# A change to a kernel

A Trainium2 kernel in Tile for eight cores. Each change is traced through the code before it is run; then its result is given, and at the end why.

## The inputs

From the reference program:

~~~python
D_MODEL = 1024
BATCH = 1
SEQ = 512
DEPTH = 2
DEC_BATCH = 1
DEC_SEQ = 512
PAST_LEN = 128
HEAD_DIM = 64
GRID_W = 64
NA_HEADS = 4
NA_WIN_H = 8
NA_WIN_W = 16
SW_HEADS = 4
SW_KV_HEADS = 2
SW_HALF_WINDOW = 128
SW_BLOCK = 128
DIL_PAIRS = ((128, 1), (512, 4), (2048, 16))
DIL_HEADS_PER_GROUP = 2
DIL_HEADS = DIL_HEADS_PER_GROUP * len(DIL_PAIRS)
DIFF_HEADS = 4
DIFF_HALF = HEAD_DIM // 2
DIFF_Q_BLOCK = 128
T5_BUCKETS = 32
T5_MAX_DIST = 128
T5_B0 = 0
T5_C0 = T5_B0 + SW_HEADS
T5_D0 = T5_C0 + DIL_HEADS
T5_HEADS = T5_D0 + DIFF_HEADS
A_W = 3 * NA_HEADS * HEAD_DIM
B_W = (SW_HEADS + 2 * SW_KV_HEADS) * HEAD_DIM
C_W = 3 * DIL_HEADS * HEAD_DIM
D_W = 3 * DIFF_HEADS * HEAD_DIM
PROJ_WIDTH = A_W + B_W + C_W + D_W
SPLIT_POINTS = (A_W, A_W + B_W, A_W + B_W + C_W)
MIX_WIDTH = (NA_HEADS + SW_HEADS + DIL_HEADS + DIFF_HEADS) * HEAD_DIM
D_FF = 2816
RMS_EPS = 1e-6
NEG_INF = -1e30
kernel_name = 'hybrid_parallel_heads_bidir_encoder'
_drawn_inputs = setup_float32
def setup_float32(seed: int = 0) -> dict:
    key = jax.random.key(0)
    ks = jax.random.split(key, 24)
    D = D_MODEL
    def nrm(k, shape, scale):
        return jax.random.normal(k, shape, jnp.float32) * scale
    return {
        'x_prompt': nrm(ks[0], (BATCH, SEQ, D), 1.0),
        'x_sample': nrm(ks[1], (DEC_BATCH, DEC_SEQ, D), 1.0),
        'c_prompt': nrm(ks[2], (BATCH, D), 1.0),
        'c_sample': nrm(ks[3], (DEC_BATCH, D), 1.0),
        'norm_attn_g': 1.0 + nrm(ks[4], (DEPTH, D), 0.05),
        'norm_ffn_g': 1.0 + nrm(ks[5], (DEPTH, D), 0.05),
        'w_ada': nrm(ks[6], (DEPTH, D, 6 * D), 0.5 * D ** -0.5),
        'b_ada': nrm(ks[7], (DEPTH, 6 * D), 0.02),
        'w_in': nrm(ks[8], (DEPTH, D, PROJ_WIDTH), D ** -0.5),
        'qkn_a': 1.0 + nrm(ks[9], (DEPTH, 2, HEAD_DIM), 0.05),
        'qkn_b': 1.0 + nrm(ks[10], (DEPTH, 2, HEAD_DIM), 0.05),
        'qkn_c': 1.0 + nrm(ks[11], (DEPTH, 2, HEAD_DIM), 0.05),
        'qkn_d': 1.0 + nrm(ks[12], (DEPTH, 2, DIFF_HALF), 0.05),
        'rpb_a': nrm(ks[13], (DEPTH, NA_HEADS, 2 * NA_WIN_H - 1, 2 * NA_WIN_W - 1), 0.1),
        'sink_b': nrm(ks[14], (DEPTH, SW_HEADS), 0.5),
        't5_table': nrm(ks[15], (T5_BUCKETS, T5_HEADS), 0.1),
        'lam_d': nrm(ks[16], (DEPTH, 4, DIFF_HALF), 0.1),
        'subln_d': 1.0 + nrm(ks[17], (DEPTH, HEAD_DIM), 0.05),
        'w_out': nrm(ks[18], (DEPTH, MIX_WIDTH, D), MIX_WIDTH ** -0.5),
        'w_up': nrm(ks[19], (DEPTH, D, 2 * D_FF), D ** -0.5),
        'conv_w': nrm(ks[20], (DEPTH, 3, 2 * D_FF), 0.3) + jnp.array([0.0, 1.0, 0.0], jnp.float32)[None, :, None],
        'conv_b': nrm(ks[21], (DEPTH, 2 * D_FF), 0.02),
        'w_down': nrm(ks[22], (DEPTH, D_FF, D), D_FF ** -0.5),
    }
def setup_float32(seed=0):
    import zlib
    import numpy as np
    out = dict(_drawn_inputs(seed))
    spreads = {}
    factors = {'norm_attn_g': 8.0,
     'qkn_a': 8.0,
     'qkn_b': 8.0,
     'qkn_c': 8.0,
     'qkn_d': 8.0,
     'rpb_a': 8.0,
     'sink_b': 8.0,
     't5_table': 8.0,
     'lam_d': 8.0,
     'subln_d': 7.085,
     'conv_b': 6.144}
    for name, (base, spread) in spreads.items():
        noise = np.random.default_rng([zlib.crc32(name.encode()), seed]).standard_normal(out[name].shape)
        drawn = base * np.exp(spread * noise) if base else spread * noise
        out[name] = __import__('jax').numpy.asarray(drawn.astype(out[name].dtype))
    for name, factor in factors.items():
        out[name] = (out[name] * factor).astype(out[name].dtype)
    return out
def setup_inputs():
    return {k: jnp.asarray(v).astype(jnp.bfloat16) for k, v in setup_float32(0).items()}
~~~

## The kernel

This version passes the check below. Parts that the changes do not touch are left out, as marked.

~~~python
import math
import numpy as np
import ml_dtypes
from concourse import bass, mybir
from concourse.libnrt import PhysicalAddress, logical_to_physical_core_id
from concourse.replica_groups import get_dma_mask_from_physical
F32 = mybir.dt.float32
F16 = mybir.dt.float16
I32 = mybir.dt.int32
BF = mybir.dt.bfloat16
ACT = mybir.ActivationFunctionType
ALU = mybir.AluOpType
AX = mybir.AxisListType
NARM = 512
NEG = -1e30
EPS = 1e-6
T5_THRESH = (1, 2, 3, 4, 5, 6, 7, 8, 12, 16, 23, 32, 46, 64, 91)
def input_shard_spec():
    return {}
def t5_bucket(rel):
    n = abs(int(rel))
    b = sum(1 for t in T5_THRESH if n >= t)
    return b + (16 if rel > 0 else 0)
# ... lines 24 to 95 left out
def send(cc, sem, src, slot):
    for arm in cc.tc.SwitchCoreId([mybir.EngineType.Pool], n=NARM):
        j, rt = routes(arm)
        cc.remote_dma_fused([
            bass.RemoteDMATransfer(
                dma_engine_mask=m, srcs=[src(jj)],
                dsts=[bass.Dst(slot(j), rid=pa.rid, pnc=pa.pnc, write_sem=sem.sem)])
            for jj, pa, m in rt])
def collective(tc, outs, sems):
    return tc.collective(replica_groups=[list(range(8))], alternate_barrier_sems=True, shared_outs=outs, sems=sems)
def kernel(tc, ins, outs):
# ... lines 107 to 113 left out
    V, S, G, T = nc.vector, nc.scalar, nc.gpsimd, nc.tensor
    cn = consts_np()
    dr = {k: nc.inline_tensor(np.ascontiguousarray(v), name="k_" + k) for k, v in cn.items()}
    with contextlib.ExitStack() as st:
        sb = st.enter_context(tc.sbuf_pool(name="sb", bufs=1))
# ... lines 119 to 125 left out
        def mmt():
            return pmm.tile([128, 512], F32, name="mm")
        def ipt():
            return pip.tile([128, 512], F32, name="ip")
        crow = sb.tile([16, 128], BF, name="crow")
        for s, nm in enumerate(("c_prompt", "c_sample")):
            sy.dma_start(out=crow[8 * s:8 * s + 8, :], in_=ins[nm][0, :].rearrange("(k p) -> k p", p=128))
        ident = sb.tile([128, 128], F32, name="ident")
        S.dma_start(out=ident[:], in_=dr["ident"][:, :])
        grow = sb.tile([32, 128], BF, name="grow")
        S.dma_start(out=grow[0:16, :], in_=ins["norm_attn_g"][:, :].rearrange("l (k p) -> (l k) p", p=128))
        S.dma_start(out=grow[16:32, :], in_=ins["norm_ffn_g"][:, :].rearrange("l (k p) -> (l k) p", p=128))
        bada = sb.tile([1, 2, 768], BF, name="mr")
        wada = [None, None]
        def gated(bi, on):
            if on is not None:
                tc.add_manual_dep(bi.ins, on.ins.name, mybir.DependencyInfo(mybir.DependencyClass.Sync, mybir.DependencyReason.DATA),
                                  reason="the load stays behind the exchange")
        def load_ada(l, on=None):
            wada[l] = sb.tile([128, 8, 768], BF, name="wd")
            for hf in range(2):
                gated(sy.dma_start(out=wada[l][:, 4 * hf:4 * hf + 4, :],
                                   in_=ins["w_ada"][l, 512 * hf:512 * hf + 512, bass.ds(pid * 768, 768)].rearrange("(k p) n -> p k n", p=128)), on)
        xin = sb.tile([128, 2, 1024], BF, name="xn")
        for s, nm in enumerate(("x_prompt", "x_sample")):
            sy.dma_start(out=xin[:, s, :], in_=ins[nm][0, bass.ds(j * 128, 128), :].rearrange("(i c) d -> c i d", c=4))
        flag = sb.tile([128, 2], F32, name="flag")
        sy.dma_start(out=flag[:], in_=dr["flag"][bass.ds(pid, 1), :].broadcast_to([128, 2]))
        hsel = sb.tile([16, 640], BF, name="usAB")
# ... lines 155 to 157 left out
        selc = sb.tile([32, 8], F32, name="selc")
        sy.dma_start(out=selc[:], in_=dr["sel"][bass.ds(pid * 32, 32), :])
        wout = sb.tile([128, 9, 1024], BF, name="wout")
        W = {}
        HEADS = ((j * 64, 256), None, (2432 + j * 64, 256), (1280 + hh * 64, 384), (1408 + hh * 64, 384), (1536 + hh * 64, 384))
        def win_part(l, slots, on=None):
            for (t, h) in slots:
                if h == 1:
                    off = 768 + (j * 64 if t == 0 else 256 + 128 * (t - 1) + kv * 64)
                else:
                    off = HEADS[h][0] + HEADS[h][1] * t
                gated(sy.dma_start(out=W["in"][:, :, 6 * t + h, :],
                                   in_=ins["w_in"][l, :, bass.ds(off, 64)].rearrange("(k p) n -> p k n", p=128)), on)
        def new_win():
            W["in"] = sb.tile([128, 8, 18, 64], BF, name="win")
        def load_wout(l, on=None):
            w = ins["w_out"]
            for h, c0, c1, r in ((0, 0, 3, 0), (1, 0, 3, 256), (0, 1, 4, 896), (1, 1, 4, 512), (0, 2, 5, 640), (1, 2, 5, 768),
                                 (0, 6, 7, 128), (1, 6, 7, 384)):
                gated(sy.dma_start(out=wout[64 * h:64 * h + 64, c0:c1 + 1:c1 - c0, :],
                                   in_=w[l, r:r + 128, :].rearrange("(a p) n -> p a n", p=64)), on)
            gated(sy.dma_start(out=wout[:, 8, :], in_=w[l, 1024:1152, :]), on)
        def load_wup(l, on=None):
            w = ins["w_up"]
            wup = W["up"] = sb.tile([128, 8, 2, 640], BF, name="wup")
            wupm = W["upm"] = sb.tile([128, 8, 2, 64], BF, name="wupm")
            for h in range(2):
                gated(sy.dma_start(out=wup[:, :, h, :],
                                   in_=w[l, :, bass.ds(2816 * h + j * 704, 640)].rearrange("(k p) n -> p k n", p=128)), on)
            for h in range(2):
                gated(sy.dma_start(out=wupm[:, :, h, :],
                                   in_=w[l, :, bass.ds(2816 * h + j * 704 + 640, 64)].rearrange("(k p) n -> p k n", p=128)), on)
        def load_wd(l, on=None):
            w = ins["w_down"]
            wd = W["d"] = sb.tile([128, 6, 1024], BF, name="wd")
            gated(sy.dma_start(out=wd[:, 0:5, :], in_=w[l, bass.ds(704 * j, 640), :].rearrange("(c p) n -> p c n", p=128)), on)
            gated(sy.dma_start(out=wd[0:64, 5, :], in_=w[l, bass.ds(704 * j + 640, 64), :]), on)
        new_win()
        win_part(0, [(0, 2), (0, 3), (1, 2), (1, 3)] + [(2, h) for h in range(6)])
        oh = sb.tile([34, 1024], BF, name="uc")
        tT = sb.tile([16, 34], BF, name="tT")
# ... lines 199 to 202 left out
        ohc = sb.tile([34, 256], BF, name="ohc")
        S.dma_start(out=ohc[:], in_=dr["ohc"][:, :])
        s0 = sb.tile([128, 3, 3], F16, name="s0")
        b0 = sb.tile([38, 3, 2, 128], F16, name="b0")
        qrow = sb.tile([2, 2, 3, 128], BF, name="usD")
        amask = sb.tile([128, 64], BF, name="amask")
        lamr = sb.tile([128, 2, 4, 32], BF, name="lamr")
        sinkr = sb.tile([128, 2], BF, name="sinkr")
        subr = sb.tile([128, 2, 64], BF, name="subr")
        def load_small():
# ... lines 213 to 221 left out
            sy.dma_start(out=subr[:].rearrange("p a b -> p (a b)"),
                         in_=ins["subln_d"][:, :].rearrange("(o a) b -> o (a b)", o=1).broadcast_to([128, 128]))
            sy.dma_start(out=amask[:], in_=dr["amask"][:, :])
        load_small()
        scra = nc.dram_tensor("scr_a", (2, 128 * 1920), BF)
        biasA = sb.tile([128, 14, 64], BF, name="biasA")
        rpbt = sb.tile([128, 15, 31], BF, name="rr")
        def load_rpb(l):
            sy.dma_start(out=rpbt[:].rearrange("p a b -> p (a b)"),
                         in_=ins["rpb_a"][l, bass.ds(j, 1), :, :].rearrange("o a b -> o (a b)").broadcast_to([128, 465]))
        def build_bias_a(l):
            rr = rpbt
            rp = sb.tile([128, 15, 128], BF, name="rp")
            G.memset(rp[:], 0.0)
            G.tensor_copy(rp[0:64, 0:14, 112:128], rr[0:64, 1:15, 0:16])
            G.tensor_copy(rp[0:64, 1:15, 0:15], rr[0:64, 1:15, 16:31])
            G.tensor_copy(rp[64:128, 0:14, 48:79], rr[64:128, 0:14, :])
            sy.dma_start(out=scra[l, :].rearrange("(p f) -> p f", p=128), in_=rp[:].rearrange("p a b -> p (a b)"))
            for c in range(4):
                o = scra[l, 127 + 1919 * c:128 + 1919 * c]
                sy.dma_start(out=biasA[32 * c:32 * c + 32, :, :],
                             in_=bass.AP(tensor=o.tensor, offset=o.offset, ap=[[4 * 1919, 32], [128, 14], [1, 64]]))
        def mask_bias_a():
            G.tensor_tensor(biasA[:], biasA[:], amask[:].unsqueeze(1).broadcast_to([128, 14, 64]), ALU.add)
        wz = wk4.tile([128, 512], F16, name="P")
        V.memset(wz[:], 0.0)
        def warm(n, src, lhs):
            p = ipt()
            for _ in range(n):
                T.matmul(p[:], lhsT=lhs, rhs=src, start=True, stop=True)
        warm(5, wz[:], wz[:, 0:128])
        ident16 = sb.tile([128, 128], F16, name="ident16")
        V.tensor_copy(ident16[:], ident[:])
        one4 = sb.tile([1, 4], F16, name="one4")
        V.memset(one4[:, 0:2], 1.0)
        V.memset(one4[:, 2:4], 0.0)
        def colform(rows, n):
            r32 = wk.tile([n, 128], F32, name="cf%d" % n)
            V.tensor_copy(r32[:], rows)
            p = mmt()
            T.transpose(p[:, 0:n], r32[:], ident[0:n, 0:n])
            return p
        def rsqrt(y, m, shape, tag, eng=None):
            E = eng or V
            t = wk.tile(shape, F32, name="nt" + tag)
# ... lines 267 to 277 left out
        cp = colform(crow[:], 16)
        warm(10, wz[:], wz[:, 0:128])
        ct = sb.tile([128, 16], F32, name="ct")
        V.tensor_copy(ct[:], cp[:, 0:16])
        ce = sb.tile([128, 16], F32, name="ce")
# ... lines 283 to 286 left out
        sl = sb.tile([128, 8, 4], F16, name="sl")
# ... lines 288 to 290 left out
        gcol = sb.tile([128, 32], F32, name="gcol")
        p = colform(grow[:], 32)
        V.tensor_copy(gcol[:], p[:, 0:32])
        warm(12, wz[:], wz[:, 0:128])
        x = sb.tile([128, 1024], F32, name="x")
        def build_x():
            for hf in range(2):
                cs = slice(512 * hf, 512 * hf + 512)
                S.activation(x[:, cs], xin[:, 0, cs], ACT.Copy, scale=flag[:, 0:1])
                V.scalar_tensor_tensor(x[:, cs], xin[:, 1, cs], flag[:, 1:2], x[:, cs], ALU.mult, ALU.add)
        mall = [None, None]
        modc = [sb.tile([128, 4, 8], F32, name="modc%d" % l) for l in range(2)]
        gates = [[None, None], [None, None]]
        def ada(l):
            msb = sb.tile([4, 768], F32, name="hs")
# ... lines 306 to 309 left out
            for c0, cw, p in halves:
                T.matmul(p[0:4, 0:cw], lhsT=one4[:], rhs=bada[:, l, c0:c0 + cw], start=False, stop=True)
            S.copy(msb[:, 0:384], halves[0][2][0:4, 0:384])
            S.copy(msb[:, 384:768], halves[1][2][0:4, 0:384])
            ma = mall[l] = sb.tile([32, 768], F32, name="mall%d" % l)
            with collective(tc, [ma[:]], 1) as cc:
                (recv,) = cc.sems
                cc.remote_dma_broadcast_einops(ma[:], msb[:], remote_sem=recv, repeat="R p f -> S (R p) f")
                cc.wait_inc(recv, 16, acquire=[ma[:]])
        def build_mod(l):
            ma = mall[l]
            p = mmt()
            for o in range(6):
                T.matmul(p[:, 8 * o:8 * o + 8], lhsT=ma[:, 128 * o:128 * o + 128], rhs=selc[:], start=True, stop=True)
            pc = wk.tile([128, 8, 6], F32, name="pc")
            V.tensor_copy(pc[:], p[:, 0:48].rearrange("p (o r) -> p r o", o=6))
            pf = pc[:].rearrange("p r o -> p (r o)")
            for i, m in enumerate((0, 1, 3, 4)):
                if i % 2 == 0:
                    V.tensor_copy(modc[l][:, i, :], pf[:, 8 * m:8 * m + 8])
                else:
                    n = i // 2
                    V.scalar_tensor_tensor(modc[l][:, i, :], pf[:, 8 * m:8 * m + 8], 1.0,
                                           gcol[:, 16 * n + 8 * l:16 * n + 8 * l + 8], ALU.add, ALU.mult)
        def build_gates(l, which=((0, 2), (1, 5))):
            ma = mall[l]
            for n, m in which:
                g = sb.tile([128, 1024], F16, name="gate%d" % n)
                c = 0
                while c < 1024:
                    r, o = divmod(1024 * m + c, 768)
                    w = min(768 - o, 1024 - c, 512)
                    p = mmt()
                    T.matmul(p[:, 0:w], lhsT=selc[:, r:r + 1].broadcast_to([32, 128]), rhs=ma[:, o:o + w], start=True, stop=True)
                    S.copy(g[:, c:c + w], p[:, 0:w])
                    c += w
                gates[l][n] = g
        qcol = sb.tile([128, 3, 2], F32, name="qcol")
        nlam = sb.tile([128, 2], F32, name="nlam")
        subg = sb.tile([128, 2, 64], F32, name="subg")
        sink = sb.tile([128, 2], F32, name="sink")
        nsink = sb.tile([128, 2], F32, name="nsink")
        def setup_q():
            qpr = sb.tile([2, 3, 128], F32, name="usAB")
            V.tensor_tensor(qpr[:], qrow[:, 0], qrow[:, 1], ALU.mult)
            V.tensor_scalar(qpr[:], qpr[:], 0.125, None, ALU.mult)
            V.tensor_scalar(qpr[:, 2, 0:64], qpr[:, 2, 0:64], 8.0 / math.sqrt(32.0), None, ALU.mult)
            return qpr
        def setup_qcol(qpr):
            p = mmt()
            for t in range(3):
                T.transpose(p[:, 2 * t:2 * t + 2], qpr[:, t, :], ident[0:2, 0:2])
            V.tensor_copy(qcol[:].rearrange("p a b -> p (a b)"), p[:, 0:6])
        def setup_rest():
            lt = sb.tile([128, 2, 2, 32], F32, name="lt")
            lv = lamr[:].rearrange("p l (a b) e -> p l a b e", b=2)
            V.tensor_tensor(lt[:], lv[:, :, :, 0, :], lv[:, :, :, 1, :], ALU.mult)
            ls = sb.tile([128, 2, 2], F32, name="ls")
            V.tensor_reduce(ls[:], lt[:], AX.X, ALU.add)
            S.activation(ls[:], ls[:], ACT.Exp)
            V.tensor_tensor(nlam[:], ls[:, :, 1], ls[:, :, 0], ALU.subtract)
            for l in range(2):
                li = 0.8 - 0.6 * math.exp(-0.3 * l)
                V.tensor_scalar(nlam[:, l:l + 1], nlam[:, l:l + 1], -li, None, ALU.add)
                V.tensor_scalar(subg[:, l, :], subr[:, l, :], 1.0 - li, None, ALU.mult)
            V.tensor_copy(sink[:], sinkr[:])
            V.tensor_scalar(nsink[:], sink[:], -1.0, None, ALU.mult)
        bias = {}
        scr = nc.dram_tensor("scr_t5", (5, 128 * 1024), BF)
        t5b = sb.tile([34, 5, 128], BF, name="usC0")
        def bias_heads():
            for c0, w in ((0, 512), (512, 128)):
                p = ipt()
                T.matmul(p[0:34, 0:w], lhsT=tT[:], rhs=hsel[:, c0:c0 + w], start=True, stop=True)
                S.copy(t5b[:].rearrange("p a b -> p (a b)")[:, c0:c0 + w], p[0:34, 0:w])
        bvec = {}
        BT = ("B", "C0", "D", "C1", "C2")
        def bias_rows(i):
            cls = i >= 3
            if i != 4:
                bvec["v"] = sb.tile([128, 512 if cls else 1024], BF, name=("ms1", "mt", "mr1", "ms2")[i])
            o0 = 256 if i == 4 else 0
            vec = bvec[i] = bvec["v"]
            for hf in range(1 if cls else 2):
                p = ipt()
                w = 256 if cls else 512
                T.matmul(p[:, 0:w], lhsT=t5b[:, i, :], rhs=(ohc if cls else oh)[:, w * hf:w * hf + w], start=True, stop=True)
                (V.tensor_copy if (i + hf) % 2 else S.copy)(vec[:, o0 + w * hf:o0 + w * hf + w], p[:, 0:w])
        def bias_write(i, on):
            if i >= 3:
                o0 = 256 * (i - 3)
                gated(sy.dma_start(out=scr[i, 0:128 * 256].rearrange("(p f) -> p f", p=128), in_=bvec[i][:, o0:o0 + 256]), on)
            else:
                gated(sy.dma_start(out=scr[i, :].rearrange("(p f) -> p f", p=128), in_=bvec[i][:]), on)
        for i in range(5):
            bias[BT[i]] = sb.tile([128, 128 if i >= 3 else 896], BF, name="bias" + BT[i])
        def bias_read(i):
            bt = bias[BT[i]]
            if i >= 3:
                sy.dma_start(out=bt[:], in_=scr[i, 127:127 + 128 * 255].rearrange("(p f) -> p f", p=128)[:, 0:128])
            else:
                o = scr[i, 127:128]
                sy.dma_start(out=bt[:], in_=bass.AP(tensor=o.tensor, offset=o.offset, ap=[[1023, 4], [4 * 1023, 32], [1, 896]]))
        ccol = [None, None]
        def load_conv(l):
            cr = sb.tile([44, 128], BF, name="cr")
            for h in range(2):
                o = 2816 * h + j * 704
                sy.dma_start(out=cr[20 * h:20 * h + 15, :],
                             in_=ins["conv_w"][l, :, bass.ds(o, 640)].rearrange("a (c p) -> a c p", p=128))
                sy.dma_start(out=cr[20 * h + 15:20 * h + 20, :],
                             in_=ins["conv_b"][l, bass.ds(o, 640)].rearrange("(c p) -> c p", p=128))
                sy.dma_start(out=cr[40:43, 64 * h:64 * h + 64], in_=ins["conv_w"][l, :, bass.ds(o + 640, 64)])
                sy.dma_start(out=cr[43:44, 64 * h:64 * h + 64],
                             in_=ins["conv_b"][l:l + 1, bass.ds(o + 640, 64)])
            return cr
        def build_conv(l, cr):
            p = colform(cr[:], 44)
            cc_ = sb.tile([128, 44], F32, name="ccol%d" % l)
            V.tensor_copy(cc_[:], p[:, 0:44])
            V.tensor_scalar(cc_[:, 20:40], cc_[:, 20:40], 0.5, None, ALU.mult)
            V.tensor_scalar(cc_[64:128, 40:44], cc_[64:128, 40:44], 0.5, None, ALU.mult)
            ccol[l] = cc_
        ssq = sb.tile([128, 2], F32, name="ssq")
        def square(hf):
            sq = sb.tile([128, 512], BF, name="sqj")
            S.activation(sq[:], x[:, 512 * hf:512 * hf + 512], ACT.Square, scale=1.0 / 32, accum_out=ssq[:, hf:hf + 1])
        def norm_scale():
            m = wk.tile([128, 1], F32, name="nm")
            V.scalar_tensor_tensor(m[:], ssq[:, 0:1], EPS, ssq[:, 1:2], ALU.add, ALU.add)
            r = wk.tile([128, 1], F32, name="nr")
            rsqrt(r[:], m[:], [128, 1], "1")
            xn = sb.tile([128, 1024], F32, name="xn")
            for hf in range(2):
                V.tensor_scalar(xn[:, 512 * hf:512 * hf + 512], x[:, 512 * hf:512 * hf + 512], r[:], None, ALU.mult)
            return xn
        def norm_turn(xn):
            ps = [mmt(), mmt()]
            for hf in range(2):
                for q in range(4):
                    k = 4 * hf + q
                    o = 256 * hf + 128 * (q % 2)
                    T.transpose(ps[q // 2][:, o:o + 128], xn[:, 128 * k:128 * k + 128], ident[:])
            return ps
# ... lines 454 to 466 left out
        vsb = sb.tile([128, 4, 4, 64], F16, name="vsb")
        vcl = sb.tile([128, 4, 128], F16, name="vcl")
        PEv, ACTv, DVEv = mybir.EngineType.PE, mybir.EngineType.Activation, mybir.EngineType.DVE
        ACC = {}
        qm = [sb.tile([128, 24], F32, name="qm%d" % i) for i in range(2)]
        qy = [sb.tile([128, 24], F32, name="qy%d" % i) for i in range(2)]
        qyr = [sb.tile([128, 4, 38], F16, name="qyr%d" % i) for i in range(2)]
# ... lines 474 to 476 left out
        def stat(n, w=4):
            if n not in ACC:
                ACC[n] = sb.tile([128, w], F32, name="st_" + n)
            return ACC[n]
# ... lines 481 to 485 left out
        ada(0)
        warm(4, wz[:], wz[:, 0:128])
        ps0 = norm_turn(xn0)
        bias_heads()
        bias_rows(2)
        build_mod(0)
        cr = None
        for l in range(2):
            hs = sb.tile([128, 2, 8, 128], F16, name="hs")
            hr = sb.tile([128, 2, 4, 8, 128], F16, name="hrcv")
            ht = sb.tile([128, 8, 128], F32, name="ht")
            if l:
                xn = norm_scale()
                warm(8, rs[1][:, 3, :], ident16[:])
                ps = norm_turn(xn)
            else:
                ps = ps0
            with collective(tc, [hr[:, 0], hr[:, 1]], 3) as cc:
                for hf in range(2):
                    ks = slice(4 * hf, 4 * hf + 4)
                    modulate(l, 0, ps, hs[:, 0], (hf,))
                    send(cc, cc.sems[hf], lambda jj: hs[:, 0, ks], lambda r: hr[:, 0, r, ks])
                modulate(l, 0, ps, ht)
                for hf in range(2):
                    V.tensor_tensor(hs[:, 1, 4 * hf:4 * hf + 4, :], ht[:, 4 * hf:4 * hf + 4, :],
                                    hs[:, 0, 4 * hf:4 * hf + 4, :], ALU.subtract)
                send(cc, cc.sems[2], lambda jj: hs[:, 1], lambda r: hr[:, 1, r])
                for hf in range(2):
                    cc.wait_inc(cc.sems[hf], 16, acquire=[hr[:, 0, :, 4 * hf:4 * hf + 4]])
                cc.wait_inc(cc.sems[2], 16, acquire=[hr[:, 1]])
            if l == 0:
                qpr = setup_q()
                setup_rest()
            warm(5, hs[:, 0, 0:4, :], ident16[:])
            vraw = sb.tile([128, 4, 128], F16, name="vraw")
            gate0 = [None]
            def vproj(r):
                p = mmt()
                for k in range(8):
                    T.matmul(p[:, 0:384], lhsT=hr[:, 0, r, k, :], rhs=W["in"][:, k, 12:18, :], start=(k == 0), stop=(k == 7))
                S.copy(vsb[:, r, :, :], p[:, 0:256].rearrange("p (a b) -> p a b", b=64))
                S.copy(vraw[:, r, :], p[:, 256:384])
            def vperm():
                p = mmt()
                for c in range(4):
                    for r in range(4):
                        T.matmul(p[32 * r:32 * r + 32, 128 * c:128 * c + 128], lhsT=ident16[:, c:128:4], rhs=vraw[:, r, :],
                                 start=True, stop=True)
                V.tensor_copy(vcl[:].rearrange("p a b -> p (a b)"), p[:])
            qkh = sb.tile([128, 6, 512], F16, name="g16")
            qkl = sb.tile([128, 6, 512], F16, name="gr")
            acc = {}
            raw = {}
            def proj_items(t):
                def piece(z, hf, k0):
                    def f():
# ... lines 542 to 549 left out
                        if hf == 1 and k0 == 4:
                            sq = wk.tile([128, 512], F16, name="sqk%d" % z)
                            S.activation(sq[:], acc[z][:], ACT.Square, scale=0.125)
                            pr = wk.tile([128, 512], F32, name="praw%d" % z)
# ... lines 554 to 557 left out
            def norm_items(t):
# ... lines 559 to 561 left out
                def f1():
                    pm = mmt()
                    for z in range(2):
                        for r in range(4):
                            T.matmul(pm[:, 6 * r + 3 * z:6 * r + 3 * z + n], lhsT=raw[(t, z)][0][:, 128 * r:128 * r + 128],
                                     rhs=s0[:, t, 0:n], start=True, stop=True)
                    mv = m[:].rearrange("p (a b) -> p a b", b=3)
                    pv = pm[:, 0:24].rearrange("p (a b) -> p a b", b=3)
                    V.tensor_scalar(mv[:, :, 0:n], pv[:, :, 0:n], EPS, None, ALU.add)
                    E = V if t == 2 else G
# ... lines 572 to 575 left out
                def f2():
                    pt = mmt()
                    pv = pt[:].bitcast(F16)
                    for r in range(4):
                        T.transpose(pv[0:38, 128 * r:128 * r + 128], yr[:, r, :], ident16[:])
                    rr = wk.tile([38, 512], F16, name="rrow")
                    V.tensor_copy(rr[:], pv[0:38, 0:512])
                    box["rr"] = rr
                def views(z):
                    a = raw[(t, z)][1][:]
                    if t == 1:
                        return (lambda h: h.rearrange("p (c u) -> p c u", c=4)), a.rearrange("p (u c) -> p c u", c=4)
                    if z == 0:
                        return (lambda h: h.rearrange("p (b c i) -> p b c i", b=4, c=4)), a.rearrange("p (b i c) -> p b c i", b=4, c=4)
                    return (lambda h: h), a
                def f3():
                    for z in range(2):
                        pb = mmt()
                        T.matmul(pb[:], lhsT=b0[:, t, z, :], rhs=box["rr"][:], start=True, stop=True)
                        pr = raw[(t, z)][1]
                        V.tensor_tensor(pr[:], pr[:], pb[:], ALU.mult)
                        drip()
                        view, src = views(z)
                        S.copy(view(qkh[:, 2 * t + z, :]), src)
                def f4():
                    for z in range(2):
                        view, src = views(z)
                        V.tensor_tensor(view(qkl[:, 2 * t + z, :]), src, view(qkh[:, 2 * t + z, :]), ALU.subtract)
                        drip()
                return [f1, f2, f3, f4]
            micro = []
            def drip(n=2):
                for _ in range(n):
                    if micro:
                        micro.pop(0)()
            ms1 = sb.tile([128, 4, 256], F16, name="ms1")
            ms2 = sb.tile([128, 4, 128], F16, name="ms2")
# ... lines 613 to 619 left out
            NEGS = {"D0": lambda b: junk[:, b:b + 1], "D1": lambda b: junk[:, 4 + b:5 + b], "A": lambda b: junk[:, b:b + 1],
                    "B": lambda b: nB[:, b:b + 1], "C0": lambda b: n3[:, b, 0, 0:1]}
            DENS = {"D0": lambda b: dD[:, 0, b:b + 1], "D1": lambda b: dD[:, 1, b:b + 1], "A": lambda b: dAB[:, b, 0:1],
                    "B": lambda b: dAB[:, b, 1:2], "C0": lambda b: n3[:, b, 0, 1:2]}
            cur = {}
            def score(ps):
                for i in range(3):
                    for (p, a0, a1, tt, q0, kk, ww) in ps:
                        qa = (qkl if i == 1 else qkh)[a0:a1, 2 * tt, q0:q0 + 128]
                        ka = (qkl if i == 2 else qkh)[a0:a1, 2 * tt + 1, kk:kk + ww]
                        T.matmul(p, lhsT=qa, rhs=ka, start=(i == 0), stop=(i == 2))
            scr4 = sb.tile([128, 4, 512], F32, name="rr_")
            turn = [0]
            def probs(p, bi, init, ng, ds_, P):
                turn[0] += 1
                sc = scr4[:, turn[0] % 4, 0:P.shape[1]]
                V.tensor_tensor_reduce(sc, p, bi, -1.0, init, ALU.add, ALU.min, ng)
                S.activation(P, sc, ACT.Exp, bias=ng, scale=-1.0, accum_out=ds_)
                drip()
            def dense_step(maps, ui, last, early=None):
                box = {}
                def f_s():
                    ps = []
                    for (nm, r0, r1, t, b, lo_, hi_, bi, init, u) in maps:
                        w = 128 * (hi_ - lo_)
                        ps.append((mmt()[:, 0:w], r0, r1, t, 128 * b, 128 * lo_, w))
                    score(ps)
                    box["P"] = []
                    for (p, *_, w), (nm, r0, r1, t, b, lo_, hi_, bi, init, u) in zip(ps, maps):
                        P = wk4.tile([128, 512], F16, name="P")
                        probs(p, bi, init, NEGS[nm](b), DENS[nm](b), P[:, 0:w])
                        box["P"].append(P)
                def f_t():
                    pt = ppt.tile([128, 2, 512], F16, name="pt")
                    PT = box["PT"] = wk.tile([128, 2, 512], F16, name="PT")
# ... lines 655 to 666 left out
                def f_p():
                    if ui not in cur:
                        cur[ui] = pu.tile([128, 2, 4, 64], F32, name="u")
                    U = cur[ui]
# ... lines 671 to 677 left out
                    elif last:
                        us = cur["us" + ui] = sb.tile([128, 2, 4, 64], F32, name="us" + ui)
# ... lines 680 to 685 left out
            nd = sb.tile([128, 4, 2, 2], F32, name="nd")
            def class_step(last, mid):
                box = {}
                def f_s():
                    ps = [mmt(), mmt()]
                    box["P"] = Ps = [wk4.tile([128, 512], F16, name="P") for _ in range(2)]
                    for c in range(4):
                        cs = slice(128 * c, 128 * c + 128)
                        score([(ps[m][:, cs], 64 * m, 64 * m + 64, 1, 128 * c, 128 * c, 128) for m in range(2)])
                    mid()
                    for c in range(4):
                        cs = slice(128 * c, 128 * c + 128)
                        for m in range(2):
                            probs(ps[m][:, cs], bias["C%d" % (m + 1)][:], 1e30, nd[:, c, m, 0:1], nd[:, c, m, 1:2], Ps[m][:, cs])
                def f_t():
                    pt = ppt.tile([128, 2, 512], F16, name="pt")
                    PT = box["PT"] = wk.tile([128, 2, 512], F16, name="PT")
                    for m in range(2):
                        for c in range(4):
                            T.transpose(pt[:, m, 128 * c:128 * c + 128], box["P"][m][:, 128 * c:128 * c + 128], ident16[:])
                    V.tensor_copy(PT[:], pt[:])
                def f_p():
                    U = mmt()[:].rearrange("p (m b d) -> p m b d", m=2, b=4)
# ... lines 709 to 722 left out
            uc = sb.tile([128, 2, 4, 64], F32, name="uc")
            full = lambda b: (0, 4)
            band = lambda b: (max(0, b - 1), min(4, b + 2))
            def toep(nm, b, lo_, hi_):
                return bias[nm][:, 384 - 128 * b + 128 * lo_:384 - 128 * b + 128 * hi_]
            def early_d():
                rd = stat("rd", 8)
                micro.append(lambda: V.reciprocal(rd[:], stat("dD", 8)[:]))
                micro.append(lambda: V.tensor_scalar(rd[:, 4:8], rd[:, 4:8], nlam[:, l:l + 1], None, ALU.mult))
            def fin_d():
# ... lines 733 to 735 left out
                sD, rD = stat("sD"), stat("rD")
                G.tensor_tensor(us[:], us[:], rd[:].rearrange("p (m b) -> p m b", m=2).unsqueeze(3).broadcast_to([128, 2, 4, 64]), ALU.mult)
                G.tensor_tensor(us[:, 0], us[:, 0], us[:, 1], ALU.add)
                G.tensor_tensor(us[:, 1], us[:, 0], us[:, 0], ALU.mult)
                def rest():
                    V.tensor_reduce(sD[:], us[:, 1], AX.X, ALU.add)
                    G.tensor_tensor(us[:, 0], us[:, 0], subg[:, l, :].unsqueeze(1).broadcast_to([128, 4, 64]), ALU.mult)
                    G.tensor_scalar(sD[:], sD[:], 1.0 / 64, EPS, ALU.mult, ALU.add)
                    rsqrt(rD[:], sD[:], [128, 4], "d", G)
                    G.tensor_tensor(ms1[:, :, 0:64], us[:, 0], rD[:].unsqueeze(2).broadcast_to([128, 4, 64]), ALU.mult)
                return rest
            def early_ab(b):
                S.activation(eB[:, b:b + 1], nB[:, b:b + 1], ACT.Exp, bias=sink[:, l:l + 1])
                micro.append(lambda: V.tensor_tensor(dAB[:, b, 1:2], eB[:, b:b + 1], dAB[:, b, 1:2], ALU.add))
                micro.append(lambda: V.reciprocal(rAB[:, b, :], dAB[:, b, :]))
            def fin_ab(b, U):
                micro.append(lambda: V.tensor_tensor(ms2[:, b, :].rearrange("p (m d) -> p m d", m=2), U[:, :, b, :],
                                                     rAB[:, b, :].unsqueeze(2).broadcast_to([128, 2, 64]), ALU.mult))
            def fin_c():
                us = cur["usC0"]
# ... lines 756 to 758 left out
                nC = lambda g: n3[:, :, g, 0]
                b3 = lambda a: a[:].unsqueeze(2).broadcast_to([128, 4, 3])
                micro.append(lambda: V.tensor_tensor(mn[:], nC(1), nC(2), ALU.min))
                micro.append(lambda: V.tensor_tensor(mn[:], mn[:], nC(0), ALU.min))
# ... lines 763 to 768 left out
                def out():
                    G.tensor_tensor(ms1[:, :, 64:128], us[:, 0], wg[:, :, 0].unsqueeze(2).broadcast_to([128, 4, 64]), ALU.mult)
                    for m in range(2):
                        G.tensor_tensor(ms1[:, :, 128 + 64 * m:192 + 64 * m], uc[:, m],
                                        wg[:, :, m + 1].unsqueeze(2).broadcast_to([128, 4, 64]), ALU.mult)
                    send(cc, cc.sems[0], lambda jj: ms1[:, jj, :], lambda r: mr1[:, r, :])
                micro.append(out)
# ... lines 776 to 781 left out
            for bb in (0, 2):
                steps.append(dense_step([
                    ("C0", 64, 128, 2, b, *band(b), toep("C0", b, *band(b)), 1e30, 0) for b in (bb, bb + 1)],
                    "C0", (lambda: None) if bb == 2 else None))
            steps.append(class_step(fin_c, lambda: (ny[1](), ny[2]())))
            for b in range(4):
                lo_, hi_ = band(b)
                steps.append(dense_step([
                    ("A", 0, 64, 0, b, 0, 4, biasA[:, 6 - 2 * b:14 - 2 * b, :].rearrange("p a b -> p (a b)"), 1e30, 0),
                    ("B", 64, 128, 0, b, lo_, hi_, toep("B", b, lo_, hi_), nsink[:, l:l + 1], 1)],
                    "AB", (lambda U, b=b: fin_ab(b, U)), (lambda b=b: early_ab(b))))
            px, pz, py = proj_items(2), proj_items(1), proj_items(0)
            nx, nz, ny = norm_items(2), norm_items(1), norm_items(0)
            mr1 = sb.tile([128, 4, 256], F16, name="mr1")
            mr2 = sb.tile([128, 4, 128], F16, name="mr2")
            for n, i in enumerate((0, 4, 1, 5, 2, 3, 6, 7)):
                px[i]()
                if l == 0 and n == 2:
                    setup_qcol(qpr)
            if l == 0:
                bias_write(2, gate0[0])
# ... lines 803 to 824 left out
            if l == 0:
                for i in (1, 3, 4, 0):
                    bias_write(i, None)
                for i in (1, 3, 4, 0):
                    bias_read(i)
                build_bias_a(0)
                load_wout(0, gate0[0])
                load_ada(1, gate0[0])
            load_wup(l, gate0[0])
            if l == 0:
                gf = [[lambda: build_gates(0, ((0, 2),))], [lambda: build_gates(0, ((1, 5),))]]
            else:
                gf = [[lambda: build_gates(1, ((1, 5),))], [lambda: build_conv(1, cr)]]
            fills = [[pz[3], pz[4], pz[5], mask_bias_a], [pz[6], pz[7], py[0], nz[0]], [py[1], py[2], py[3]],
                     [nz[1], py[4], py[5], py[6], nz[2]], [py[7], nz[3], ny[0]], [], [ny[3]], *gf]
            n = len(steps)
            with collective(tc, [mr1[:], mr2[:]], 2) as cc:
                for i in range(n + 2):
                    if i < n:
                        steps[i][0]()
                    if 0 <= i - 1 < n:
                        steps[i - 1][1]()
                    for f in (fills[i] if i < len(fills) else []):
                        f()
# ... lines 849 to 851 left out
                    if 5 <= i < n:
                        warm(3, qkh[:, 4, :], ident16[:])
                    for f in todo:
                        f()
# ... lines 856 to 859 left out
            if l == 0:
                cr = load_conv(0)
            mt = sb.tile([128, 9, 128], F16, name="mt")
            dd = sb.tile([128, 128], F16, name="dd")
# ... lines 864 to 866 left out
            def residual(p, n, hf):
                t = wk.tile([128, 512], F32, name="praw0")
                cs = slice(512 * hf, 512 * hf + 512)
                V.tensor_tensor(t[:], p[:], gates[l][n][:, cs], ALU.mult)
                (V if hf else G).tensor_tensor(x[:, cs], x[:, cs], t[:], ALU.add)
                square(hf)
            po = [mmt(), mmt()]
            for i, part in enumerate(parts):
# ... lines 875 to 877 left out
                for q, (src, c) in enumerate(part):
                    T.transpose(pv[:, 128 * q:128 * q + 128], src, ident16[:])
                V.tensor_copy(mt[:, o:o + len(part), :].rearrange("p a b -> p (a b)"), pv[:, 0:128 * len(part)])
                for hf in range(2):
# ... lines 882 to 886 left out
            hs2 = sb.tile([128, 8, 128], F16, name="hs")
            xn = norm_scale()
            warm(8, mt[:, 0:4, :], ident16[:])
            ps = norm_turn(xn)
            h2 = sb.tile([128, 4, 8, 128], F16, name="hrcv")
# ... lines 892 to 898 left out
            if l == 0:
                build_conv(0, cr)
                ada(1)
            else:
                prm = sb.tile([128, 128], F32, name="ms1")
                prm16 = sb.tile([128, 128], F16, name="ms2")
                for q in (prm, prm16):
                    V.tensor_copy(q[:].rearrange("p (i c) -> p c i", c=4), ident[:].rearrange("p (c i) -> p c i", c=4))
                warm(8, hs2[:, 0:4, :], ident16[:])
            load_wd(l, gate0[0])
            g16 = sb.tile([128, 4, 6, 128], F16, name="g16")
            up0 = [None]
            def up(lhs, ks=range(8), p=None):
                p = p or mmt()
                for k in ks:
                    g0 = T.matmul(p[:], lhsT=lhs(k), rhs=h2[:, :, k, :], start=(k == 0), stop=(k == 7))
                    up0[0] = up0[0] or g0
                return p
            def conv(p, cw, o):
                S.activation(o[:], p[:], ACT.Identity, bias=cw[3], scale=cw[1])
                V.scalar_tensor_tensor(o[:, 1:512], p[:, 0:511], cw[0], o[:, 1:512], ALU.mult, ALU.add)
                V.scalar_tensor_tensor(o[:, 0:511], p[:, 1:512], cw[2], o[:, 0:511], ALU.mult, ALU.add)
            def canon(a):
                return a.rearrange("p (b i c) -> p b c i", b=4, c=4)
            def flat(a):
                return a.rearrange("p (b c i) -> p b c i", b=4, c=4)
            def blk(a):
                return a.rearrange("p (b t) -> p b t", b=4)
# ... lines 927 to 930 left out
            def glu(c, act, fin):
                n = 128 if c < 5 else 64
                uv = wk.tile([128, 512], F32, name="praw0")
                ug = wk.tile([128, 512], F32, name="praw1")
# ... lines 935 to 950 left out
                def act2():
                    th = box["th"] = wk.tile([128, 512], F32, name="PT")
                    S.activation(flat(th[0:n, :]), canon(ug[0:n, :]), ACT.Tanh)
                    pr = box["pr"] = wk.tile([128, 512], F32, name="pr")
                    (V if c == 4 else G).tensor_tensor(flat(pr[0:n, :]), canon(uv[0:n, :]), canon(ug[0:n, :]), ALU.mult)
                def fin2():
                    V.scalar_tensor_tensor(g16[0:n, :, c, :], blk(box["th"][0:n, :]), 1.0, blk(box["pr"][0:n, :]), ALU.add, ALU.mult)
                return act2, fin2
            rs = [sb.tile([128, 4, 512], F16, name=n_) for n_ in ("hs", "xn")]
            rr_ = sb.tile([128, 2, 4, 512], F16, name="rr_")
            if l == 1:
                xb = sb.tile([128, 1024], BF, name="ht")
            def down(hf, b, p, cs):
                for c in cs:
                    kk = 128 if c < 5 else 64
                    T.matmul(p[:], lhsT=g16[0:kk, b, c, :], rhs=W["d"][0:kk, c, 512 * hf:512 * hf + 512],
                             start=(c == 5), stop=(c == 4))
            def shed(hf, b, p):
                if b % 2:
                    S.copy(rs[hf][:, b, :], p[:])
                else:
                    V.tensor_copy(rs[hf][:, b, :], p[:])
            if l == 1:
                xall = sb.tile([128, 2, 8, 512], BF, name="win")
                G.memset(xall[:].bitcast(F32), 0.0)
            with collective(tc, [rr_[:, 0], rr_[:, 1]] + ([xall[:, 0], xall[:, 1]] if l else []), 4 if l else 2) as cc:
                act, fin = glu(5, lambda: None, lambda: None)
                if l == 0:
                    cr = load_conv(1)
                    new_win()
                    load_rpb(1)
# ... lines 982 to 987 left out
                ps = [mmt() for _ in range(4)]
                for c in (5, 0, 1, 2, 3):
                    for b in range(4):
                        down(0, b, ps[b], (c,))
                fin()
                for b in range(4):
                    down(0, b, ps[b], (4,))
                    shed(0, b, ps[b])
                send(cc, cc.sems[0], lambda jj: rs[0][:, jj], lambda r: rr_[:, 0, r])
                for b in range(4):
                    p = mmt()
                    down(1, b, p, (5, 0, 1, 2, 3, 4))
                    shed(1, b, p)
                send(cc, cc.sems[1], lambda jj: rs[1][:, jj], lambda r: rr_[:, 1, r])
                for hf in range(2):
                    cc.wait_inc(cc.sems[hf], 16, acquire=[rr_[:, hf]])
                if l == 0:
                    build_mod(1)
                    build_gates(1, ((0, 2),))
                else:
                    px_ = []
                    for hf in range(2):
                        p = ipt()
                        T.matmul(p[:], lhsT=prm[:], rhs=x[:, 512 * hf:512 * hf + 512], start=True, stop=True)
                        px_.append(p)
                for hf in range(2):
                    p = mmt()
                    for r in range(4):
                        T.matmul(p[:], lhsT=(prm16 if l else ident16)[:], rhs=rr_[:, hf, r, :], start=(r == 0), stop=(r == 3))
                    if l == 0:
                        residual(p, 1, hf)
                        continue
                    cs = slice(512 * hf, 512 * hf + 512)
                    t = wk.tile([128, 512], F32, name="praw0")
# ... lines 1022 to 1040 left out
~~~

## The check

Each version is built for the chip and then run in the instruction-level simulator with its race detector on. The run must end, and the outputs must be finite and agree with the reference within bounds. A version can fail by a data race, a semaphore race, a deadlock, NaN or inf, wrong values, a read of memory that it has not written, or a refusal by the build. The simulator fills memory that was never written with NaN and refuses most reads of bytes that still belong to an earlier tile. Tile gives a tile its slot at its first write; tiles of one tag take their slots in the order in which the code first writes them, while other ready work may be reordered; a deadlock over slots is found when the kernel is built.

## Change 1, to the kernel above

~~~diff
--- before.py
+++ after.py
@@ -331,8 +331,11 @@
                     n = i // 2
                     V.scalar_tensor_tensor(modc[l][:, i, :], pf[:, 8 * m:8 * m + 8], 1.0,
                                            gcol[:, 16 * n + 8 * l:16 * n + 8 * l + 8], ALU.add, ALU.mult)
+        selc16 = sb.tile([32, 8], F16, name="selc16")
+        V.tensor_copy(selc16[:], selc[:])
         def build_gates(l, which=((0, 2), (1, 5))):
-            ma = mall[l]
+            ma = sb.tile([32, 768], F16, name="usAB")
+            V.tensor_copy(ma[:], mall[l][:])
             for n, m in which:
                 g = sb.tile([128, 1024], F16, name="gate%d" % n)
                 c = 0
@@ -340,7 +343,7 @@
                     r, o = divmod(1024 * m + c, 768)
                     w = min(768 - o, 1024 - c, 512)
                     p = mmt()
-                    T.matmul(p[:, 0:w], lhsT=selc[:, r:r + 1].broadcast_to([32, 128]), rhs=ma[:, o:o + w], start=True, stop=True)
+                    T.matmul(p[:, 0:w], lhsT=selc16[:, r:r + 1].broadcast_to([32, 128]), rhs=ma[:, o:o + w], start=True, stop=True)
                     S.copy(g[:, c:c + w], p[:, 0:w])
                     c += w
                 gates[l][n] = g
@@ -515,8 +518,12 @@
                 cc.wait_inc(cc.sems[2], 16, acquire=[hr[:, 1]])
             if l == 0:
                 qpr = setup_q()
+                build_gates(0)
                 setup_rest()
-            warm(5, hs[:, 0, 0:4, :], ident16[:])
+            else:
+                warm(2, hs[:, 0, 0:4, :], ident16[:])
+                build_gates(1, ((1, 5),))
+            warm(1, hs[:, 0, 0:4, :], ident16[:])
             vraw = sb.tile([128, 4, 128], F16, name="vraw")
             gate0 = [None]
             def vproj(r):
@@ -831,12 +838,8 @@
                 load_wout(0, gate0[0])
                 load_ada(1, gate0[0])
             load_wup(l, gate0[0])
-            if l == 0:
-                gf = [[lambda: build_gates(0, ((0, 2),))], [lambda: build_gates(0, ((1, 5),))]]
-            else:
-                gf = [[lambda: build_gates(1, ((1, 5),))], [lambda: build_conv(1, cr)]]
             fills = [[pz[3], pz[4], pz[5], mask_bias_a], [pz[6], pz[7], py[0], nz[0]], [py[1], py[2], py[3]],
-                     [nz[1], py[4], py[5], py[6], nz[2]], [py[7], nz[3], ny[0]], [], [ny[3]], *gf]
+                     [nz[1], py[4], py[5], py[6], nz[2]], [py[7], nz[3], ny[0]], [], [ny[3]], []]
             n = len(steps)
             with collective(tc, [mr1[:], mr2[:]], 2) as cc:
                 for i in range(n + 2):
@@ -994,6 +997,8 @@
                     down(0, b, ps[b], (4,))
                     shed(0, b, ps[b])
                 send(cc, cc.sems[0], lambda jj: rs[0][:, jj], lambda r: rr_[:, 0, r])
+                if l == 0:
+                    build_conv(1, cr)
                 for b in range(4):
                     p = mmt()
                     down(1, b, p, (5, 0, 1, 2, 3, 4))
~~~

### Trace

1. The diff, hunk by hunk.
 - Hunk 1: new tile `selc16` [32,8] F16 in `sb`, copied from `selc`. `build_gates` now makes `ma` [32,768] F16 under name `usAB` in `sb` (bufs=1) and copies `mall[l]` into it.
 - Hunk 2: the gate matmul takes `selc16` as its stationary operand.
 - Hunk 3: after the first collective of a layer, `build_gates(0)` runs between `setup_q()` and `setup_rest()` for l=0, and `build_gates(1, ((1, 5),))` runs for l=1. The warm counts change from 5 to 1, or to 2+1.
 - Hunk 4: the `gf` fills are removed, so gates and `build_conv(1, cr)` leave the attention steps, and one empty fill list stays.
 - Hunk 5: `build_conv(1, cr)` is called in the l=0 down projection after the first send.

2. `selc16`. `V.tensor_copy(selc16[:], selc[:])` reads `selc`, whose writer is printed earlier: `sy.dma_start(out=selc[:], in_=dr["sel"][bass.ds(pid * 32, 32), :])`. The new name holds 16 bytes of data per partition and no other printed tile has it. The old matmul had F32 on both sides and the new one has F16 on both, so the operand dtypes agree. `build_mod` still uses `selc` with F32 `ma = mall[l]`; that line is unchanged. The copy itself closes here.

3. Shapes in `build_gates`. For m=2, c=0: `divmod(2048,768)` gives r=2, o=512, w=min(256,1024,512)=256. Next c=256: `divmod(2304,768)` gives r=3, o=0, w=512. Then c=768: 2816 gives r=3, o=512, w=256, and c reaches 1024. For m=5: 5120 gives r=6, o=512, w=256; then r=7 with w=512 and w=256. All indices stay inside [32,768] and 8 columns. `lhsT` is [32,128] and `rhs` is [32,w], with output at most 512 fp32, within the one-bank limit that the Trainium skill's PSUM page gives. Each gate half-row takes three `mmt()` tiles, so `build_gates(0)` takes six.

4. Precision. `mall` is rounded to F16, about 2^-11 relative, and the gate `g` was already F16. That the `selc` values are selectors cannot be read, since `consts_np` is left out, but its use in picking rows in `build_gates` fits 0/1 values. The extra rounding is about the size of one already taken, so wrong values are not the suspicion to follow.

5. The name `usAB`. Printed users in order of first write:
 - `hsel = sb.tile([16, 640], BF, name="usAB")`, 1280 bytes, last printed read in `bias_heads()`, which runs before the layer loop.
 - `qpr = sb.tile([2, 3, 128], F32, name="usAB")`, 1536 bytes.
 - new `ma`, 768*2 = 1536 bytes.
 - `us` for `"us" + ui` with ui `"AB"`, [128,2,4,64] F32, 2048 bytes.
 The slot is already 2048 bytes, so nothing grows. With `bufs=1` there is one slot, and a tile of this tag gets it only when the preceding tile's last access is done.

6. Question: is `qpr` finished when `ma` is first written? At l=0 the order is `qpr = setup_q()`, whose `V.tensor_tensor(qpr[:], qrow[:, 0], qrow[:, 1], ALU.mult)` takes the slot, and then immediately `build_gates(0)`, with `V.tensor_copy(ma[:], mall[l][:])`. The readers of `qpr` come later: in the loop over `(0, 4, 1, 5, 2, 3, 6, 7)`, `if l == 0 and n == 2: setup_qcol(qpr)`, where `T.transpose(p[:, 2 * t:2 * t + 2], qpr[:, t, :], ident[0:2, 0:2])` runs for t=0,1,2. So `qpr` is live across the whole of `build_gates(0)`. The copy into `ma` must wait for those three transposes.

7. Question: can the transposes be moved ahead of the gate matmuls, since other ready work may be reordered? Their inputs `qpr` and `ident` are ready without `ma`. Their output, however, is `p = mmt()`, a tile of tag `mm`. The six tiles of `build_gates(0)` are also `mmt()`, and their first writes stand earlier in the code. First writes within a tag keep code order. The `mm` tile of `setup_qcol` therefore gets its slot only after the first gate `mm` tile has been written by
 `T.matmul(p[:, 0:w], lhsT=selc16[:, r:r + 1].broadcast_to([32, 128]), rhs=ma[:, o:o + w], ...)`.
 More `pmm` slots would not help, because the constraint is the order and not a shortage.

8. The chain with names:
 - write of `ma` waits for release of `qpr`;
 - release of `qpr` waits for the three transposes in `setup_qcol`;
 - those transposes wait for their `mm` tile, which follows the gate `mm` tiles;
 - the first gate `mm` tile is written by a matmul that reads `ma`.
 That is a closed cycle. In the kernel before, `ma = mall[l]` took no `usAB` slot; the next taker was `us` of the attention steps, after `setup_qcol`, so the cycle is new.

9. The other calls. `build_gates(1, ((0, 2),))` at the end of l=0 takes `usAB` after the attention `us`; the next `ma`, at l=1, follows three matmuls that already read the previous one. Neither has a live later reader in the printed code. `gate1` for l=1 is first written after `residual(p, 1, hf)` of l=0 has read the old one in code order, which the release covers.

10. Hunk 4. The fill list still has eight entries, the last one empty, guarded by `fills[i] if i < len(fills) else []`. How the left-out lines set `gate0[0]` is not visible, and nothing here rests on it. No printed wait belongs only to the removed lambdas.

11. Hunk 5. `cr = load_conv(1)` comes earlier in the same `if l == 0` path, so `build_conv(1, cr)` reads a written tile. Its `colform` takes one `mm` tile after all four `ps` tiles have been shed, so that position has no cyclic hold. The `cf44` scratch and `ccol1` are local to it, and `ccol[1]` is needed only in layer 1.

12. Weighing. The memory sizes, operand kinds and later calls close. The cycle of steps 6 to 8 does not depend on timing, since every schedule must honour both the single `usAB` slot and the order of `mm` first writes. It is met when the scheduler allots slots, before any value is computed. The forecast is that the build reports a deadlock over slots at the first `build_gates(0)`.

Verdict before the run: it deadlocks (chance of passing: 4 in 100).

### Result

The version deadlocked.

~~~text
concourse.bass_interp.DeadlockException: Deadlock detected!
Tile usAB_1933 (needed by I-1934, InstTensorCopy from kernel.py::338) is waiting for a slot of tag 'usAB' (without tag= or offset=, a tile's tag is its name) of pool 'sb' (bufs=1); all of that tag's slots are held by usAB_1929.
Tile mr1_1984 (needed by I-2212, InstRemoteDMABroadcastHostgenTriggerAnt from kernel.py::844) is waiting for a slot of tag 'mr1' (without tag= or offset=, a tile's tag is its name) of pool 'sb' (bufs=1); all of that tag's slots are held by mr1_344.
If the tiles on a line above must be live at the same time, raise bufs= for their tag or give some of them another tag.
Core 0, ins I-1937, InstMatmult from kernel.py::346 deadlocked waiting for instruction I-1934, InstTensorCopy from kernel.py::338 to complete in instruction I-1937
Core 0, ins I-1938, InstTensorCopy from kernel.py::347 deadlocked waiting for instruction I-1937, InstMatmult from kernel.py::346 to complete in instruction I-1938
Core 0, ins I-1940, InstMatmult from kernel.py::346 deadlocked waiting for instruction I-1934, InstTensorCopy from kernel.py::338 to complete in instruction I-1940
Core 0, ins I-1940, InstMatmult from kernel.py::346 deadlocked waiting for instruction I-1937, InstMatmult from kernel.py::346 to start in instruction I-1940
Core 0, ins I-1941, InstTensorCopy from kernel.py::347 deadlocked waiting for instruction I-1940, InstMatmult from kernel.py::346 to complete in instruction I-1941
Core 0, ins I-1941, InstTensorCopy from kernel.py::347 deadlocked waiting for instruction I-1938, InstTensorCopy from kernel.py::347 to start in instruction I-1941
Core 0, ins I-1943, InstMatmult from kernel.py::346 deadlocked waiting for instruction I-1940, InstMatmult from kernel.py::346 to start in instruction I-1943
Core 0, ins I-1944, InstTensorCopy from kernel.py::347 deadlocked waiting for instruction
~~~

## Trying a fix

Step 8 already names this cycle. The message's usAB_1929 is `qpr`, usAB_1933 is `ma` at I-1934, and I-1937 is the waiting gate matmul. The mr1 line is likely downstream. The repair must finish `qpr` before `ma`; calling `setup_qcol` first does so without more SBUF.

~~~diff
--- before.py
+++ after.py
@@ -519,4 +519,5 @@
             if l == 0:
                 qpr = setup_q()
+                setup_qcol(qpr)
                 build_gates(0)
                 setup_rest()
@@ -804,6 +805,4 @@
             for n, i in enumerate((0, 4, 1, 5, 2, 3, 6, 7)):
                 px[i]()
-                if l == 0 and n == 2:
-                    setup_qcol(qpr)
             if l == 0:
                 bias_write(2, gate0[0])
~~~

The three transposes and their `mm` tile now come before the first gate tile, and they need only `qpr` and `ident`, so `usAB` is released before `ma` is written. No tile is added or enlarged, and `qcol` is only written earlier. The `mr1` wait should vanish with the stalled work. The remaining risk is a fault in the left-out lines, or one in the moved `build_conv(1, cr)`, that the deadlock hid. Chance of passing: 86 in 100.

The patched version passed the check.

The pass confirms that finishing `qpr` before `ma` removes the deadlock; the patched version was not run on a chip. It cures the fault and keeps every part of the change. It gives up the later place of `setup_qcol` among the `px` items, so the gate matmuls now follow its transposes. "The repair must finish `qpr` before `ma`" is too strong: a name of its own for `ma` would also break the cycle, for 1536 more bytes per partition.

## Why change 1 failed

A tag of a `bufs=1` pool has one slot, which passes on only after the last use of the tile that holds it, and tiles of one tag are first written in code order. The cycle as traced here uses both rules, one for `usAB` and one for `mm`. The printed part of the message names the `usAB` wait; the `mm` link is read from the code and the order rule. Before the change `build_gates` read `mall[l]` directly and took no `usAB` slot, and at l=0 its calls stood in the `gf` fills, after `setup_qcol(qpr)`, so this cycle did not exist.

On a chip. The build stops while the instructions are being ordered, so no program exists and nothing reaches a chip.

The trace in hindsight. Steps 6 to 8 decided it, and they hold.

Step 10, "The fill list still has eight entries, the last one empty", counts the new list rightly, but "still" is false: with the two lists of `gf` there were nine before the change. Nothing rests on it. In step 3, "Each gate half-row takes three `mmt()` tiles" should say each whole gate row of 1024 columns; the total of six is right. Step 11, "`ccol[1]` is needed only in layer 1", rests on use that is partly left out (`glu`). Its "The `cf44` scratch and `ccol1` are local to it" is false: `build_conv(0, cr)` takes a `cf44` tile too, and `ccol1` is handed on through `ccol[l] = cc_`. Neither makes a cycle.

Steps 5, 8 and 9 count a `us` tile of the `"AB"` steps as a user of `usAB`, which the printed code does not support. Those steps pass `lambda U, b=b: fin_ab(b, U)`, which needs an argument, while the last `"C0"` step passes `lambda: None`; and `fin_ab` reads `U` itself. The `"AB"` steps therefore seem to take the left-out branch before `elif last:`. The largest printed `usAB` tile is then 1536 bytes, not 2048; the tag still does not grow, and the cycle does not depend on it.

Step 4 rests on `consts_np`, left out; the patched version, which keeps the F16 copies, passed, so the rounding stays within the bounds of the check.

To carry over. When a change gives a new tile an existing name in a `bufs=1` pool, find the last use of the tile before it under that name, and check that this use does not itself wait, through the order of another tag or any other dependency, for work that needs the new tile. With more slots, the tiles to check are all those that still hold a slot of that name.
